# A change to a kernel

A Trainium2 kernel in raw Bass. Each change is traced through the code before it is run; then its result is given, and at the end why.

## The inputs

From the reference program:

~~~python
D_MODEL = 1024
BATCH = 1
SEQ = 256
DEPTH = 1
DEC_BATCH = 1
DEC_SEQ = 1024
PAST_LEN = 512
GRID_W = 64
HEAD_DIM = 64
ATTN_SCALE = HEAD_DIM ** -0.5
EPS = 1e-6
NA_HEADS = 8
NA_WIDTH = NA_HEADS * HEAD_DIM
NA_KH = 8
NA_KW = 16
NA_QCB = 16
NA_KCB = 32
NA_NCB = GRID_W // NA_QCB
WA_Q_HEADS = 8
WA_KV_HEADS = 2
WA_GROUP = WA_Q_HEADS // WA_KV_HEADS
WA_WIDTH = WA_Q_HEADS * HEAD_DIM
WA_KV_WIDTH = WA_KV_HEADS * HEAD_DIM
WINDOW = 128
WA_BLOCK = 128
ROPE_HALF = HEAD_DIM // 2
ROPE_BASE = 10000.0
IN_SPLITS = (NA_WIDTH, NA_WIDTH, NA_WIDTH, NA_WIDTH,
             WA_WIDTH, WA_KV_WIDTH, WA_KV_WIDTH, WA_WIDTH,
             D_MODEL, D_MODEL)
D_IN = 4 * NA_WIDTH + 2 * WA_WIDTH + 2 * WA_KV_WIDTH + 2 * D_MODEL
kernel_name = "hybrid_natten_swa_diffusion_step"
_drawn_inputs = setup_inputs
def setup_inputs(seed: int = 0) -> dict:
    key = jax.random.key(seed)
    ks = jax.random.split(key, 20)
    f32 = jnp.float32
    nrm = lambda k, shp, s: jax.random.normal(k, shp, f32) * s
    return {
        "x_prompt": nrm(ks[0], (BATCH, SEQ, D_MODEL), 1.0),
        "x_sample": nrm(ks[1], (DEC_BATCH, DEC_SEQ, D_MODEL), 1.0),
        "cache_a_k": nrm(ks[2], (DEC_BATCH, DEPTH, PAST_LEN, NA_HEADS, HEAD_DIM), 1.0),
        "cache_a_v": nrm(ks[3], (DEC_BATCH, DEPTH, PAST_LEN, NA_HEADS, HEAD_DIM), 1.0),
        "cache_b_k": nrm(ks[4], (DEC_BATCH, DEPTH, PAST_LEN, WA_KV_HEADS, HEAD_DIM), 1.0),
        "cache_b_v": nrm(ks[5], (DEC_BATCH, DEPTH, PAST_LEN, WA_KV_HEADS, HEAD_DIM), 1.0),
        "c": nrm(ks[6], (DEC_BATCH, D_MODEL), 1.0),
        "c_ctx": nrm(ks[7], (D_MODEL,), 1.0),
        "w_ada": nrm(ks[8], (DEPTH, D_MODEL, 3 * D_MODEL), D_MODEL ** -0.5),
        "b_ada": nrm(ks[9], (DEPTH, 3 * D_MODEL), 0.02),
        "w_in": nrm(ks[10], (DEPTH, D_MODEL, D_IN), D_MODEL ** -0.5),
        "rpb_a": nrm(ks[11], (DEPTH, NA_HEADS, 2 * NA_KH - 1, 2 * NA_KW - 1), 0.1),
        "sink_b": nrm(ks[12], (DEPTH, WA_Q_HEADS), 0.5),
        "w_br_a": nrm(ks[13], (DEPTH, NA_WIDTH, D_MODEL), NA_WIDTH ** -0.5),
        "w_br_b": nrm(ks[14], (DEPTH, WA_WIDTH, D_MODEL), WA_WIDTH ** -0.5),
        "w_out": nrm(ks[15], (DEPTH, D_MODEL, D_MODEL), D_MODEL ** -0.5),
        "final_norm_g": 1.0 + nrm(ks[16], (D_MODEL,), 0.02),
    }
def setup_inputs(seed=0):
    import zlib
    import numpy as np
    out = dict(_drawn_inputs(seed))
    spreads = {}
    factors = {'cache_a_k': 3.364,
     'cache_a_v': 3.015,
     'cache_b_k': 3.808,
     'cache_b_v': 3.406,
     'rpb_a': 64.0,
     'sink_b': 28.856,
     'final_norm_g': 8.197}
    for name, (base, spread) in spreads.items():
        noise = np.random.default_rng([zlib.crc32(name.encode()), seed]).standard_normal(out[name].shape)
        drawn = base * np.exp(spread * noise) if base else spread * noise
        out[name] = __import__('jax').numpy.asarray(drawn.astype(out[name].dtype))
    for name, factor in factors.items():
        out[name] = (out[name] * factor).astype(out[name].dtype)
    return out
~~~

## The kernel

This version passes the check below. Parts that the changes do not touch are left out, as marked.

~~~python
from contextlib import ExitStack
import numpy as np
import concourse.bass as bass
from concourse import mybir
F32 = mybir.dt.float32
F32R = mybir.dt.float32r
ALU = mybir.AluOpType
ACT = mybir.ActivationFunctionType
AX = mybir.AxisListType
P = 128
D = 1024
KD = D // P
LAT, PROMPT = 1024, 256
TOK = LAT + PROMPT
PAST = 512
HD = 64
# ... lines 17 to 28 left out
NB = KR * KC
# ... lines 30 to 34 left out
VH = 10
UNIT = 320
UNITS = TOK // UNIT
GROUPS = [(0, 512), (512, 512), (1024, 256)]
GATE_BLOCKS = 24
GPP = 3
STEPS = 10
# ... lines 42 to 44 left out
def split_mm(eng, out, lhs, rhs, n_k, begun=None):
    for k in range(n_k):
        for i, (a, b) in enumerate(((0, 0), (0, 1), (1, 0))):
            mm = eng.matmul(out, lhs(a, k), rhs(b, k), start=(k == 0 and i == 0), stop=(k == n_k - 1 and i == 2))
            if begun is not None and k == 0 and i == 0:
                mm.then_inc(begun, 1)
    return mm
def split(eng, hi, lo, src, one, hi_sem, hi_value, lo_sem):
    eng.tensor_tensor(hi, src, one[:, :].to_broadcast(list(src.shape)), ALU.mult).then_inc(hi_sem, 1)
    eng.wait_ge(hi_sem, hi_value)
    eng.tensor_tensor(lo, src, hi.bitcast(F32), ALU.subtract).then_inc(lo_sem, 1)
def startup(nc, io, hm, ident, wv, wkb):
    with ExitStack() as ctx:
        def sb(name, shape, dt=F32):
            return ctx.enter_context(nc.sbuf_tensor(name, shape, dt))
        def ps(name, shape):
            return ctx.enter_context(nc.psum_tensor(name, shape, F32))
        def sem(name):
            return nc.alloc_semaphore(name=name)
        XG = [(0, 4), (4, 4), (8, 2)]
        x4, x2 = sb("x4", [P, 2, 4, D]), sb("x2", [P, 2, D])
        wada = sb("wada", [P, 4, D])
        vraw = sb("vraw", [P, 2, VH * HD])
        h32 = sb("h32", [P, 2, 512])
        modrow = wada[0:2, 0:2, :].rearrange("p a b -> p (a b)")
        kraw = wada[:, 3, :]
        ccol = sb("ccol", [P, KD, 2])
        scol = sb("scol", [P, KD, 2])
# ... lines 73 to 79 left out
        one = sb("one", [P, 1])
        mod_ps = ps("mod_ps", [P, 4, 512])
        t_ps = ps("t_ps", [P, 2, 512])
# ... lines 83 to 89 stand in the diff
        sq_done, rms_done, rstd_done, xn_done, xt_done = (
            sem(n) for n in ("sq_done", "rms_done", "rstd_done", "xn_done", "xt_done"))
        h_done, hi_done, lo_done, v_hi, v_lo, k_hi, k_lo = (
# ... lines 93 to 98 stand in the diff
        def _(sp):
            def load_x(g):
                t0, n = XG[g]
# ... lines 102 to 138 stand in the diff
            act.activation(scol[:, :, :], ccol[:, :, :], ACT.Silu).then_inc(silu_done, 1)
            act.wait_ge(eps_set, 1)
            def norms(g):
                t0, n = XG[g]
                act.wait_ge(x_in[g], 16)
                for t in range(n):
                    if t0 + t > 0:
                        act.wait_ge(sq_done, t0 + t)
                    act.activation(junk[:, :], x(g)[:, t, :], ACT.Square, accum_out=ss[:, t0 + t:t0 + t + 1]
                                   ).then_inc(sq_done, 1)
                act.wait_ge(sq_done, t0 + n)
# ... lines 150 to 159 stand in the diff
                if i >= 2:
                    act.wait_ge(lo_done, i - 1)
# ... lines 162 to 164 left out
        @block.tensor
        def _(pe):
# ... lines 167 to 175 stand in the diff
            pe.wait_ge(mod_row, 1)
            for b in range(2 * KD):
                mm = pe.transpose(mod_ps[:, 0, 2 * b:2 * b + 2], modrow[:, b * P:(b + 1) * P], ident[0:2, 0:2])
            mm.then_inc(mod_t, 1)
            for i, (g, k) in enumerate(chunks):
# ... lines 181 to 183 left out
                for t in range(XG[g][1]):
                    mm = pe.transpose(t_ps[:, i % 2, t * P:(t + 1) * P], x(g)[:, t, k * P:(k + 1) * P], ident[:, :])
                mm.then_inc(xt_done, 1)
        @block.vector
        def _(dve):
            def normalise(g):
                t0, n = XG[g]
                dve.wait_ge(rms_done, g + 1)
                dve.reciprocal(rstd[:, t0:t0 + n], rms[:, t0:t0 + n]).then_inc(rstd_done, 1)
                dve.wait_ge(rstd_done, g + 1)
                for t in range(n):
# ... lines 195 to 201 stand in the diff
            dve.wait_ge(small_in, 32)
            for s in range(2):
                dve.tensor_tensor(modc[:, :, s], mod_ps[:, 0, 0:4 * KD].rearrange("p (b s) -> p b s", s=2)[:, :, s],
                                  bcol[:, :], ALU.add).then_inc(mod_c, 1)
            dve.wait_ge(mod_c, 2)
# ... lines 207 to 213 stand in the diff
                dve.tensor_copy(hm[:, 0, k, t0:t0 + n], h32[:, i % 2, 0:n]).then_inc(hi_done, 1)
                dve.wait_ge(hi_done, i + 1)
                dve.tensor_tensor(hm[:, 1, k, t0:t0 + n], h32[:, i % 2, 0:n], hm[:, 0, k, t0:t0 + n].bitcast(F32),
                                  ALU.subtract).then_inc(lo_done, 1)
SWAP16 = [(i + 16) % 32 for i in range(32)]
def values(nc, io, hm, wv, wkb, wq, craw):
    with ExitStack() as ctx:
        def sb(name, shape, dt=F32):
            return ctx.enter_context(nc.sbuf_tensor(name, shape, dt))
        def ps(name, shape):
            return ctx.enter_context(nc.psum_tensor(name, shape, F32))
        def sem(name):
            return nc.alloc_semaphore(name=name)
        vst = sb("vst", [P, 2, VH, 2 * HD], F32R)
        vout = sb("vout", [P, 2, VH * HD])
        kst = sb("kst", [P, 2, TOK], F32R)
        kout = sb("kout", [P, PROMPT])
        cos, sin = sb("cos_v", [P, LAT]), sb("sin_v", [P, LAT])
        raw, swp, rot = sb("raw_v", [P, 512]), sb("swp_v", [P, 512]), sb("rot_v", [P, 512])
# ... lines 233 to 246 stand in the diff
            sem(n) for n in ("k_raw", "k_swp", "k_cos", "k_sin", "k_rot", "kv_hi", "kv_lo", "k_copy", "k_out"))
        block = ctx.enter_context(nc.Block())
        TT = TOK // P
        NU = 2 * TT
        HW = VH * HD // 2
        @block.sync
        def _(sp):
            sp.dma_start(gcc[:, :, :], io["c_col"]).then_inc(small_in, 16)
# ... lines 255 to 260 stand in the diff
            load_gate_weights(1)
            sp.dma_start(craw[:, :], io["w_q"][0]).then_inc(q_in, 16)
            for t in range(TT):
# ... lines 264 to 269 stand in the diff
                if t * P >= LAT:
                    s = t - LAT // P
                    sp.wait_ge(v_copy, 2 * s + 2)
                    sp.dma_start(io["new_av"][s * P:(s + 1) * P, :], vout[:, s, 0:8 * HD]).then_inc(vo_out, 16)
# ... lines 274 to 285 stand in the diff
            sp.wait_ge(g_out, 16)
# ... lines 287 to 297 stand in the diff
                    if k == 0:
                        pe.wait_ge(silu_done, 1)
                    pe.wait_ge(wg_in[k % 2], 16 * (k // 2 + 1))
                    for c in range(2):
# ... lines 302 to 352 stand in the diff
                if g < 2:
                    dve.tensor_tensor(rot[:, :], raw[:, :], cos[:, t0:t0 + n], ALU.mult).then_inc(k_cos, 1)
                    dve.stream_shuffle(swp[:, :], raw[:, :], SWAP16).then_inc(k_swp, 1)
                    dve.wait_ge(k_sin, g + 1)
                    dve.wait_ge(k_cos, g + 1)
                    dve.tensor_tensor(rot[:, :], rot[:, :], swp[:, :], ALU.add).then_inc(k_rot, 1)
                    dve.wait_ge(k_rot, g + 1)
                else:
                    dve.tensor_copy(kout[:, :], rot[:, 0:n]).then_inc(k_copy, 1)
                dve.tensor_copy(kst[:, 0, t0:t0 + n], rot[:, 0:n]).then_inc(k_hi, 1)
# ... lines 363 to 368 stand in the diff
                              ).then_inc(g_row, 1)
def pairs(nc, io, hm, ident, wq, craw, branch):
    A = branch == "a"
    with ExitStack() as ctx:
        def sb(name, shape, dt=F32):
            return ctx.enter_context(nc.sbuf_tensor(f"{name}_{branch}", shape, dt))
        def ps(name, shape):
            return ctx.enter_context(nc.psum_tensor(f"{name}_{branch}", shape, F32))
        def sem(name):
            return nc.alloc_semaphore(name=f"{name}_{branch}")
        wkg = sb("wkg", [P, 2, 2, D], F32R)
        wraw = sb("wraw", [P, D])
# ... lines 381 to 393 left out
        one = sb("one", [P, 1])
# ... lines 395 to 399 left out
        if A:
# ... lines 401 to 404 left out
            kout = sb("kout", [P, PROMPT])
        else:
            band = sb("band", [P, 3, NB])
            cos, sin = sb("cos", [P, LAT]), sb("sin", [P, LAT])
            raw, swp, rot = sb("raw", [P, 512]), sb("swp", [P, 512]), sb("rot", [P, 512])
# ... lines 410 to 418 left out
        PROJ = 2 if A else 1
# ... lines 420 to 434 left out
        w_in, q_in = sem("w_in"), sem("q_in")
        craw_in, w_hi, w_lo = sem("craw_in"), sem("w_hi"), sem("w_lo")
# ... lines 437 to 481 left out
        def _(sp):
            with sp.Fori(0, PAIRS) as p:
# ... lines 484 to 506 left out
                else:
                    kv = p // 2
# ... lines 509 to 576 left out
        def _(pe):
            with pe.Fori(0, PAIRS) as p:
                pe.wait_ge(exp_done, p * 2 * STEPS)
                for n in range(NG):
                    i, g, bank = PROJECTED[n]
                    t0, tn = GROUPS[g]
# ... lines 583 to 587 left out
                    mm = split_mm(pe, s_ps[:, bank, 0:tn], lambda a, k: wt(i, a, k),
                                  lambda b, k: hm[:, b, k, t0:t0 + tn], KD, w_begun if n % 3 == 0 else None)
                    mm.then_inc(proj_done, 1)
                def unit(u):
                    i, t0 = PROJ + u // UNITS, (u % UNITS) * UNIT
                    if u % UNITS == 0:
                        pe.wait_ge(w_lo, p * TILES + i)
                    pe.wait_ge(g_done, p * GPP * UNITS + u)
                    mm = split_mm(pe, d_ps[:, 0:UNIT], lambda a, k: wt(i, a, k),
                                  lambda b, k: hm[:, b, k, t0:t0 + UNIT], KD, w_begun if u % UNITS == 0 else None)
                    mm.then_inc(d_done, 1)
# ... lines 599 to 608 left out
                def scores(s):
# ... lines 610 to 618 left out
                    for t in range(2):
                        if s < 2:
                            mm = score(s, t, s_ps[:, 2 * t, 0:PROMPT], lambda h, r: kk[r, h, LAT:TOK])
                            continue
                        score(s, t, s_ps[:, 2 * t + s % 2, :], lambda h, r: kc[r, h, :])
                        if A:
                            j = (s - 2) % 4
                            mm = score(s, t, near_bank(s, t),
                                       lambda h, r: grid(kk[r, h, :], 4 * t, KR, KC0[j], KC))
                        else:
                            w0 = min(max(s - 3, 0), 5) * P
                            mm = score(s, t, near_bank(s, t), lambda h, r: kk[r, h, w0:w0 + NB])
                    mm.then_inc(s_done, 1)
                def transposes(s, c):
# ... lines 633 to 637 left out
                    for b, (kb, t) in enumerate(chunk_blocks(s)[c]):
                        mm = pe.transpose(t_ps[:, n % 2, b * P:(b + 1) * P], probs_block(s, t, kb), ident[:, :])
                    mm.then_inc(t_done, 1)
                def weighted(s, half):
                    if s == 0:
                        pe.wait_ge(vw_in, (p + 1) * 16 * (17 if A else 2))
                    last_chunk = CHUNKS[s] if half or s < 2 else 2
                    pe.wait_ge(lo_done, p * NCHUNK + CHUNK0[s] + last_chunk)
                    if half == 0:
# ... lines 647 to 650 left out
                    elif half == 0:
# ... lines 652 to 660 left out
                    for n, (v, b0, c0, nb) in enumerate(work):
                        for part in range(2):
                            mm = pe.matmul(o_ps[:, c0 * P:(c0 + nb) * P], v, pt[:, part, b0 * P:(b0 + nb) * P],
                                           start=(half == 0 and n == 0 and part == 0),
                                           stop=((half == 1 or s < 2) and n == len(work) - 1 and part == 1),
                                           skip_group_check=True)
                    mm.then_inc(pvb_done if half else pva_done, 1)
                for s in range(STEPS + 1):
                    if s < STEPS:
# ... lines 670 to 684 stand in the diff
            if A:
                act.dma_start(rowm[:, :, :], io["rowmask"]).then_inc(const_in, 16)
# ... lines 687 to 692 left out
            with act.Fori(0, PAIRS) as p:
                act.wait_ge(craw_in, (p + 1) * 32)
                for h in range(2):
                    r0 = HD * h
                    act.activation(kc[r0:r0 + HD, h, :], craw[r0:r0 + HD, 0:PAST], ACT.Copy,
                                   scale=QSCALE if A else 1.0).then_inc(ckh, 1)
                act.activation(vc[:, :, :, 0:HD],
                               craw[:, PAST:PAST + 4 * CH * HD].rearrange("p (b h c) -> p b h c", h=CH, c=HD),
                               ACT.Copy).then_inc(cvh, 1)
                for n in range(NG):
                    _, g, bank = PROJECTED[n]
                    t0, tn = GROUPS[g]
                    tok, bank = slice(t0, t0 + tn), s_ps[:, bank, 0:tn]
                    act.wait_ge(proj_done, p * NG + n + 1)
                    if A and n < 3:
                        act.activation(tiled(q1[0:HD, 0, tok]), rows(bank[0:HD, :]), ACT.Copy).then_inc(xa, 1)
                        act.wait_ge(xd, p * 9 + 2 * n + 1)
                        act.activation(tiled(q1[0:HD, 1, tok]), rows(bank[HD:P, :]), ACT.Copy).then_inc(xa, 1)
                    elif A:
                        act.activation(kk[0:HD, 0, tok], bank[0:HD, :], ACT.Copy, scale=QSCALE).then_inc(xa, 1)
                    else:
# ... lines 714 to 717 left out
                        act.activation((rot if g == 2 else raw)[:, 0:tn], bank, ACT.Copy, scale=QSCALE).then_inc(r_raw, 1)
# ... lines 719 to 725 left out
                if A:
                    act.wait_ge(ko_done, p + 1)
                    act.dma_start(io["new_ak"][p], kout[:, :]).then_inc(ko_out, 16)
                def high(s, chunks):
                    for c in chunks:
                        n = CHUNK0[s] + c
                        cols = len(chunk_blocks(s)[c]) * P
                        act.wait_ge(t_done, p * NCHUNK + n + 1)
                        if c == 0:
                            act.wait_ge(pva_done, p * STEPS + s)
                        if c == 2:
                            act.wait_ge(pvb_done, p * (STEPS - 2) + s - 2)
                        act.activation(pt[:, 0, c * 512:c * 512 + cols], t_ps[:, n % 2, 0:cols], ACT.Copy
                                       ).then_inc(hi_done, 1)
# ... lines 740 to 757 left out
                def gate(u):
                    act.wait_ge(d_done, p * GPP * UNITS + u + 1)
                    act.wait_ge(g_out[u % 2], (p * (GPP * UNITS // 2) + u // 2) * 16)
                    act.activation(gst[:, u % 2, :], d_ps[:, 0:UNIT], ACT.Copy).then_inc(g_done, 1)
                    if u > 0:
                        gate_out(u - 1)
                def low_half(s):
# ... lines 765 to 768 left out
                    act.wait_ge(o_done, p * STEPS + s)
                    act.activation(otmp[:, :], o_ps[HD:P, 0:2 * P], ACT.Copy).then_inc(ot_done, 1)
# ... lines 771 to 784 stand in the diff
                act.dma_start(io["o_d"][p + base], ost[:, :]).then_inc(o_out, 16)
            act.wait_ge(g_out[0], PAIRS * GPP * UNITS // 2 * 16)
# ... lines 787 to 791 left out
        def _(dve):
# ... lines 793 to 796 left out
            with dve.Fori(0, PAIRS) as p:
                if not A:
                    dve.tensor_copy(nsk[:, :], nsink[:, bass.ds(p * 2, 2)]).then_inc(nsk_done, 1)
                for h in range(2):
                    r0, r1 = HD * h, HD * (1 - h)
                    dve.wait_ge(ckh, p * 2 + h + 1)
                    dve.scalar_tensor_tensor(out=kc[r1:r1 + HD, h, :], in0=craw[r0:r0 + HD, 0:PAST],
                                             scalar=QSCALE if A else 1.0, in1=kc[r0:r0 + HD, h, :].bitcast(F32),
                                             op0=ALU.mult, op1=ALU.subtract).then_inc(c_split, 1)
                dve.wait_ge(cvh, p + 1)
                dve.tensor_tensor(vc[:, :, :, HD:],
                                  craw[:, PAST:PAST + 4 * CH * HD].rearrange("p (b h c) -> p b h c", h=CH, c=HD),
                                  vc[:, :, :, 0:HD].bitcast(F32), ALU.subtract).then_inc(c_split, 1)
                for n in range(NG):
                    _, g, bank = PROJECTED[n]
                    t0, tn = GROUPS[g]
                    tok, bank = slice(t0, t0 + tn), s_ps[:, bank, 0:tn]
                    if A:
                        dve.wait_ge(proj_done, p * NG + n + 1)
                    if A and n < 3:
# ... lines 817 to 819 left out
                        dve.tensor_tensor(tiled(q2[0:HD, tok]), rows(bank[0:HD, :]), tiled(q1[0:HD, 0, tok]).bitcast(F32),
                                          ALU.subtract)
                        dve.wait_ge(xa, p * 9 + 2 * n + 2)
                        dve.wait_ge(xd, p * 9 + 2 * n + 1)
                        dve.tensor_tensor(tiled(q2[HD:P, tok]), rows(bank[HD:P, :]), tiled(q1[HD:P, 1, tok]).bitcast(F32),
                                          ALU.subtract).then_inc(x_used, 1)
                    elif A:
# ... lines 827 to 829 left out
                        if g == 2:
                            dve.wait_ge(ko_out, p * 16)
                            dve.tensor_copy(kout[:, :], bank).then_inc(ko_done, 1)
# ... lines 833 to 838 left out
                    else:
                        dve.wait_ge(r_raw, p * 3 + n + 1)
                        if g < 2:
                            dve.wait_ge(x_used, p * NG + n)
                            dve.tensor_tensor(rot[:, :], raw[:, :], cos[:, tok], ALU.mult).then_inc(r_cos, 1)
                            dve.stream_shuffle(swp[:, :], raw[:, :], SWAP16).then_inc(r_swp, 1)
# ... lines 845 to 848 left out
                            dve.tensor_tensor(rot[:, :], rot[:, :], swp[:, :], ALU.add).then_inc(r_rot, 1)
                            dve.wait_ge(r_rot, p * 2 + g + 1)
                        for h in range(2):
                            dve.tensor_copy(q1[HD:P, h, tok], rot[h * HD:(h + 1) * HD, 0:tn]).then_inc(xd, 1)
# ... lines 853 to 858 left out
                def low(s, chunks):
                    for c in chunks:
                        n = CHUNK0[s] + c
                        cols = len(chunk_blocks(s)[c]) * P
                        dve.wait_ge(hi_done, p * NCHUNK + n + 1)
                        dve.tensor_tensor(pt[:, 1, c * 512:c * 512 + cols], t_ps[:, n % 2, 0:cols],
                                          pt[:, 0, c * 512:c * 512 + cols].bitcast(F32), ALU.subtract).then_inc(lo_done, 1)
# ... lines 866 to 903 left out
                def normalise(s):
                    dve.wait_ge(exp_done, p * 2 * STEPS + 2 * s + 2)
                    if s > 0:
                        dve.wait_ge(p_done, p * 2 * STEPS + 2 * s)
                    if A:
                        dve.reciprocal(rden[:, :], den[:, :]).then_inc(r_done, 1)
                    else:
                        dve.wait_ge(esk_done, p * 2 * STEPS + 2 * s + 2)
                        dve.tensor_tensor(den2[:, :], den[:, :], esk[:, :], ALU.add).then_inc(den_done, 1)
                        dve.wait_ge(den_done, p * STEPS + s + 1)
                        dve.reciprocal(rden[:, :], den2[:, :]).then_inc(r_done, 1)
                    dve.wait_ge(r_done, p * STEPS + s + 1)
                    for t in range(2):
                        dve.tensor_scalar(probs_run(s, t), probs_run(s, t), rden[:, t:t + 1], None, ALU.mult
                                          ).then_inc(p_done, 1)
# ... lines 919 to 947 left out
def finish(nc, io):
    with ExitStack() as ctx:
        def sb(name, shape, dt=F32):
            return ctx.enter_context(nc.sbuf_tensor(f"{name}_f", shape, dt))
        def sem(name):
            return nc.alloc_semaphore(name=f"{name}_f")
        CT = 256
# ... lines 955 to 957 left out
        wb = sb("wb", [P, 2, KD, D], F32R)
        wo = sb("wo", [P, 2, KD, D], F32R)
# ... lines 960 to 962 left out
        tp = sb("tp", [P, 2, 2, CT])
        mg = sb("mg", [P, 2, KD, CT], F32R)
        x, y = sb("x", [P, 2, D]), sb("y", [P, 2, D])
        gate, gain = sb("gate", [P, D]), sb("gain", [P, D])
# ... lines 967 to 969 left out
        y_ps = ctx.enter_context(nc.psum_tensor("y_ps", [P, 2, D], F32))
        w_in = [sem(f"w_in{s}") for s in range(4)]
        w_hi, w_lo_dve, w_lo_pool = sem("w_hi"), sem("w_lo_dve"), sem("w_lo_pool")
# ... lines 973 to 975 left out
        sig_done, b_done, b_prod, summed, mg_hi, mg_lo = (
            sem(n) for n in ("sig", "b_done", "b_prod", "summed", "mg_hi", "mg_lo"))
# ... lines 978 to 981 left out
        block = ctx.enter_context(nc.Block())
        WT = 2 * KD
# ... lines 984 to 990 stand in the diff
            w = wb if m < KD else wo
            return w[:, 0, m % KD, :], w[:, 1, m % KD, :]
        def wait_split(eng, m):
            if m in DVE_TILES:
                eng.wait_ge(w_lo_dve, DVE_TILES.index(m) + 1)
            else:
                eng.wait_ge(w_lo_pool, POOL_TILES.index(m) + 1)
# ... lines 998 to 1003 left out
        def _(sp):
            def load_w(m):
# ... lines 1006 to 1008 left out
                sp.dma_start(raw_w(m), src).then_inc(w_in[m % 4], 16)
# ... lines 1010 to 1030 left out
            def body(i, first, last):
                for j in range(GSLOTS, KD):
                    if first:
# ... lines 1034 to 1036 left out
                if first:
                    load_w(WT - 2)
                    load_w(WT - 1)
                    sp.dma_start(gain[:, :], io["gain"].to_broadcast([P, D])).then_inc(gain_in, 16)
                if not last:
                    load_oz(i + 1, 0)
                    load_oz(i + 1, 1)
# ... lines 1044 to 1051 stand in the diff
                stream = io["gate_d"][bass.ds(i // (LAT // CT), 1), :].to_broadcast([P, D])
                if not first:
                    sp.wait_ge(gated, i * 4)
                sp.dma_start(gate[:, :], stream).then_inc(gate_in, 16)
# ... lines 1056 to 1068 left out
        def _(act):
# ... lines 1070 to 1072 left out
            def high(m):
                act.wait_ge(w_in[m % 4], (m // 4 + 1) * 16)
                act.activation(parts(m)[0], raw_w(m), ACT.Copy).then_inc(w_hi, 1)
# ... lines 1076 to 1080 left out
            high(0)
            silu(0, 2)
            silu(0, 3)
            high(1)
            high(2)
            act.wait_ge(eps_set, 1)
            def body(i, first, last):
                sigmoid(i, 0)
# ... lines 1089 to 1099 stand in the diff
                for e in range(2):
                    act.wait_ge(res, i * 4 + 2 * e + 2)
                    act.activation(x[:, e, :], y[:, e, :], ACT.Square, accum_out=ss[:, e:e + 1]).then_inc(sq_done, 1)
                    act.wait_ge(sq_done, i * 2 + e + 1)
                    if not first:
                        act.wait_ge(r_done, i * 2 + e - 1)
                    act.activation(rms[:, e:e + 1], ss[:, e:e + 1], ACT.Sqrt, bias=epsc[:, 0:1], scale=1.0 / D
# ... lines 1107 to 1109 left out
        def _(pool):
            def og_low(i, n):
# ... lines 1112 to 1117 stand in the diff
            def body(i, first, last):
                for j in range(KD):
                    pool.wait_ge(b_prod, (i * KD + j) * 2 + 2)
                    pool.tensor_tensor(tp[:, j % 2, 0, :], tp[:, j % 2, 0, :], tp[:, j % 2, 1, :], ALU.add
                                       ).then_inc(summed, 1)
                    pool.wait_ge(mg_hi, i * KD + j + 1)
# ... lines 1124 to 1134 stand in the diff
            turns(pool, body)
        @block.tensor
        def _(pe):
            def body(i, first, last):
                for j in range(KD):
                    if first:
                        wait_split(pe, j)
                    for br in range(2):
                        if j == 0:
                            pe.wait_ge(og_lo, i * PIECES + 2 * br + 2)
                        if not (first and j < 2):
                            pe.wait_ge(b_prod, 2 * (i * KD + j - 2) + br + 1)
                        split_mm(pe, b_ps[:, j % 2, br, 0:CT],
                                 lambda a, k: wb[:, a, j, (4 * br + k) * P:(4 * br + k + 1) * P],
                                 lambda b, k: og[:, b, 4 * br + k, :], 4).then_inc(b_done, 1)
                for e in range(2):
                    for n in range(2):
                        if not first:
                            pe.wait_ge(gated, i * 4 + 2 * e + n - 3)
                        for k in range(KD):
                            if e == 0 and n == 0:
                                pe.wait_ge(mg_lo, i * KD + k + 1)
                                if first:
                                    wait_split(pe, KD + k)
                            for q, (a, b) in enumerate(((0, 0), (0, 1), (1, 0))):
                                mm = pe.matmul(y_ps[:, e, n * 512:(n + 1) * 512], mg[:, a, k, e * P:(e + 1) * P],
                                               wo[:, b, k, n * 512:(n + 1) * 512],
                                               start=(k == 0 and q == 0), stop=(k == KD - 1 and q == 2))
                        mm.then_inc(y_mm, 1)
            turns(pe, body)
        @block.vector
        def _(dve):
# ... lines 1167 to 1173 left out
                dve.tensor_copy(og[:, 0, 2 * n:2 * n + 2, :], oz[:, n % 2, 0, :, :]).then_inc(og_hi, 1)
            def low(m):
# ... lines 1176 to 1181 stand in the diff
            gate_o(0, 2)
            gate_o(0, 3)
            low(1)
            low(2)
            def body(i, first, last):
                for j in range(KD):
                    dve.wait_ge(sig_done, i * KD + j + 1)
                    if not (first and j < 2):
                        dve.wait_ge(mg_lo, i * KD + j - 1)
                    for br in range(2):
                        dve.wait_ge(b_done, (i * KD + j) * 2 + br + 1)
# ... lines 1193 to 1201 stand in the diff
                if first:
                    dve.wait_ge(gain_in, 16)
                dve.wait_ge(gate_in, (i + 1) * 16)
                for e in range(2):
                    dve.wait_ge(x_in[e], (i + 1) * 16)
                    if not first:
                        dve.wait_ge(y_out[e], i * 16)
                    for n in range(2):
                        half = slice(n * 512, (n + 1) * 512)
                        dve.wait_ge(y_mm, i * 4 + 2 * e + n + 1)
                        dve.tensor_tensor(y[:, e, half], y_ps[:, e, half], gate[:, half], ALU.mult).then_inc(gated, 1)
                        dve.wait_ge(gated, i * 4 + 2 * e + n + 1)
                        dve.tensor_tensor(y[:, e, half], y[:, e, half], x[:, e, half], ALU.add).then_inc(res, 1)
# ... lines 1215 to 1220 left out
def build(nc, io):
    before = nc.snapshot_sems()
    with ExitStack() as ctx:
        hm = ctx.enter_context(nc.sbuf_tensor("h", [P, 2, KD, TOK], F32R))
        ident = ctx.enter_context(nc.sbuf_tensor("ident_sb", [P, P], F32))
        wq = ctx.enter_context(nc.sbuf_tensor("wq", [P, 2, D], F32R))
        craw = ctx.enter_context(nc.sbuf_tensor("craw", [P, D], F32))
        with ExitStack() as first:
            wv = first.enter_context(nc.sbuf_tensor("wv", [P, 2, KD, VH * HD], F32R))
            wkb = first.enter_context(nc.sbuf_tensor("wkb", [P, 2, D], F32R))
            startup(nc, io, hm, ident, wv, wkb)
            values(nc, io, hm, wv, wkb, wq, craw)
        pairs(nc, io, hm, ident, wq, craw, "a")
        nc.clear_and_free_semaphores(nc.allocated_since(before))
        nc.all_engine_barrier()
        pairs(nc, io, hm, ident, wq, craw, "b")
    finish(nc, io)
def constants():
# ... lines 1239 to 1254 left out
    half = HD // 2
# ... lines 1256 to 1303 left out
    io = {}
# ... lines 1305 to 1307 left out
        io[name] = nc.dram_tensor(name, shape, F32, kind="Internal").ap()
    for name, shape in OUTS.items():
        io[name] = nc.dram_tensor(name, shape, F32, kind="ExternalOutput").ap()
# ... lines 1311 to 1317 left out
~~~

## The check

Each version is built for the chip and then run in the instruction-level simulator with its race detector on. The run must end, and the outputs must be finite and agree with the reference within bounds. A version can fail by a data race, a semaphore race, a deadlock, NaN or inf, wrong values, a read of memory that it has not written, or a refusal by the build. The simulator fills memory that was never written with NaN and refuses most reads of bytes that still belong to an earlier tile. The race detector takes semaphore waits and drains, with what follows from them, as order. Queue order serves between TensorE's matmuls and transposes, except in the row-tile case below; on another engine it does not order a compute instruction's write after an earlier compute instruction's read, whatever the distance. It also counts as data races, when nothing orders them, two engines on one PSUM bank and 32-partition quadrant, reads included; two matmuls from different row tiles of one tiling mode into one bank and quadrant; and two Pool instructions in which different Q7 cores both read or both write the same 16 partitions, the cores being counted from each operand's start partition. A wait on an engine's compute instruction covers its earlier compute instructions. Most reads of SBUF or PSUM bytes last written under another tensor's name are refused, padding included.

## Change 1, to the kernel above

~~~diff
--- before.py
+++ after.py
@@ -83,7 +83,7 @@
         junk = ps("junk", [P, D])
         small_in, ident_in, kraw_in, eps_set = sem("small_in"), sem("ident_in"), sem("kraw_in"), sem("eps_set")
         x_in = [sem(f"x_in{g}") for g in range(3)]
-        wada_in = [sem(f"wada_in{i}") for i in range(4)]
+        wada_in = [sem(f"wada_in{i}") for i in range(8)]
         vraw_in = [sem(f"vraw_in{i}") for i in range(2)]
         silu_done, wada_used, mod_row, mod_t, mod_c, mod_ready = (
             sem(n) for n in ("silu_done", "wada_used", "mod_row", "mod_t", "mod_c", "mod_ready"))
@@ -93,6 +93,8 @@
             sem(n) for n in ("h_done", "hi_done", "lo_done", "v_hi", "v_lo", "k_hi", "k_lo"))
         block = ctx.enter_context(nc.Block())
         chunks = [(g, k) for g in range(3) for k in range(KD)]
+        def wslot(i):
+            return wada[:, i % 8, :] if i % 8 < 4 else x4[:, 1, i % 8 - 4, :]
         def x(g):
             return x4[:, g, :, :] if g < 2 else x2
         @block.sync
@@ -102,37 +104,37 @@
                 sp.dma_start(x(g)[:, :, :], io["x"][t0 * P:(t0 + n) * P, :].rearrange("(t p) d -> p t d", p=P)
                              ).then_inc(x_in[g], 16)
             def load_wada(i):
-                if i >= 4:
-                    sp.wait_ge(wada_used, i - 3)
+                if i >= 8:
+                    sp.wait_ge(wada_used, i - 7)
                 k, half = i // 2, i % 2
-                sp.dma_start(wada[:, i % 4, :], io["w_ada"][k * P:(k + 1) * P, half * D:(half + 1) * D]
-                             ).then_inc(wada_in[i % 4], 16)
+                sp.dma_start(wslot(i), io["w_ada"][k * P:(k + 1) * P, half * D:(half + 1) * D]
+                             ).then_inc(wada_in[i % 8], 16)
             sp.dma_start(ccol[:, :, :], io["c_col"]).then_inc(small_in, 16)
             sp.dma_start(bcol[:, :], io["b_col"]).then_inc(small_in, 16)
             for i in range(2 * KD):
                 load_wada(i)
-                if i == KD:
+                if i == 10:
                     load_x(0)
             sp.dma_start(ident[:, :], io["ident"]).then_inc(ident_in, 16)
+            sp.wait_ge(wada_used, 2 * KD)
             load_x(1)
+            sp.dma_start(kraw, io["w_kb"]).then_inc(kraw_in, 16)
             for k in range(KD):
                 if k >= 2:
                     sp.wait_ge(v_lo, k - 1)
                 sp.dma_start(vraw[:, k % 2, :], io["w_v"][:, k, :]).then_inc(vraw_in[k % 2], 16)
                 if k == 2:
                     load_x(2)
-            sp.wait_ge(wada_used, 2 * KD)
-            sp.dma_start(kraw, io["w_kb"]).then_inc(kraw_in, 16)
         @block.gpsimd
         def _(pool):
             pool.memset(epsc[:, :], EPS).then_inc(eps_set, 1)
             pool.memset(one[:, :], 1.0).then_inc(eps_set, 1)
             pool.wait_ge(eps_set, 2)
+            pool.wait_ge(kraw_in, 16)
+            split(pool, wkb[:, 0, :], wkb[:, 1, :], kraw, one, k_hi, 1, k_lo)
             for k in range(KD):
                 pool.wait_ge(vraw_in[k % 2], 16 * (k // 2 + 1))
                 split(pool, wv[:, 0, k, :], wv[:, 1, k, :], vraw[:, k % 2, :], one, v_hi, k + 1, v_lo)
-            pool.wait_ge(kraw_in, 16)
-            split(pool, wkb[:, 0, :], wkb[:, 1, :], kraw, one, k_hi, 1, k_lo)
         @block.scalar
         def _(act):
             act.wait_ge(small_in, 32)
@@ -150,10 +152,11 @@
                 act.activation(rms[:, t0:t0 + n], ss[:, t0:t0 + n], ACT.Sqrt, bias=epsc[:, 0:1], scale=1.0 / D
                                ).then_inc(rms_done, 1)
             norms(0)
-            norms(1)
             act.wait_ge(mod_ready, 1)
             for i, (g, k) in enumerate(chunks):
-                if i == KD + 2:
+                if i == 4:
+                    norms(1)
+                if i == KD + 4:
                     norms(2)
                 n, stream = XG[g][1] * P, int(g == 2)
                 act.wait_ge(xt_done, i + 1)
@@ -167,9 +170,9 @@
             pe.wait_ge(silu_done, 1)
             for i in range(2 * KD):
                 k, half = i // 2, i % 2
-                pe.wait_ge(wada_in[i % 4], 16 * (i // 4 + 1))
+                pe.wait_ge(wada_in[i % 8], 16 * (i // 8 + 1))
                 for c in range(2):
-                    mm = pe.matmul(mod_ps[0:2, 2 * half + c, :], scol[:, k, :], wada[:, i % 4, c * 512:(c + 1) * 512],
+                    mm = pe.matmul(mod_ps[0:2, 2 * half + c, :], scol[:, k, :], wslot(i)[:, c * 512:(c + 1) * 512],
                                    start=(k == 0), stop=(k == KD - 1))
                 mm.then_inc(wada_used, 1)
             pe.wait_ge(ident_in, 16)
@@ -195,7 +198,6 @@
                     dve.tensor_scalar(x(g)[:, t, :], x(g)[:, t, :], rstd[:, t0 + t:t0 + t + 1], None, ALU.mult
                                       ).then_inc(xn_done, 1)
             normalise(0)
-            normalise(1)
             dve.wait_ge(wada_used, 2 * KD)
             dve.tensor_copy(modrow, mod_ps[0:2, :, :].rearrange("p a b -> p (a b)")).then_inc(mod_row, 1)
             dve.wait_ge(mod_t, 1)
@@ -207,7 +209,9 @@
             dve.tensor_copy(modf[:, 0:KD, :], modc[:, 0:KD, :]).then_inc(mod_c, 1)
             dve.tensor_scalar(modf[:, KD:, :], modc[:, KD:, :], 1.0, None, ALU.add).then_inc(mod_ready, 1)
             for i, (g, k) in enumerate(chunks):
-                if i == KD + 2:
+                if i == 4:
+                    normalise(1)
+                if i == KD + 4:
                     normalise(2)
                 t0, n = XG[g][0] * P, XG[g][1] * P
                 dve.wait_ge(h_done, i + 1)
@@ -233,14 +237,15 @@
         wgate = sb("wgate", [P, 2, D])
         gcc, gsc = sb("gcc", [P, KD, 2]), sb("gsc", [P, KD, 2])
         gb, grow = sb("gb", [2, D]), sb("grow", [2, D])
-        v_ps = ps("v_ps", [P, 4, 512])
+        v_ps = ps("v_ps", [P, 3, 512])
+        k_ps = ps("k_ps", [P, 3, 512])
         g_ps = ps("g_ps", [P, 2, 512])
         one = sb("one_v", [P, 1])
         ones_set, q_in, q_hi, q_lo = sem("v_ones"), sem("v_q_in"), sem("v_q_hi"), sem("v_q_lo")
         small_in, table_in, silu_done = sem("v_small_in"), sem("v_table_in"), sem("v_silu")
         wg_in = [sem(f"wg_in{i}") for i in range(2)]
         wg_used, g_row, g_out = sem("wg_used"), sem("g_row"), sem("g_out")
-        mm_done, v_hi, v_lo, v_copy = sem("v_mm"), sem("v_hi2"), sem("v_lo2"), sem("v_copy")
+        mm_done, k_mm, v_hi, v_lo, v_copy = sem("v_mm"), sem("v_k_mm"), sem("v_hi2"), sem("v_lo2"), sem("v_copy")
         v_out = [sem(f"v_out{i}") for i in range(2)]
         vo_out = sem("vo_out")
         k_raw, k_swp, k_cos, k_sin, k_rot, k_hi, k_lo, k_copy, k_out = (
@@ -255,6 +260,14 @@
             sp.dma_start(gb[:, :], io["b_gate"].to_broadcast([2, D])).then_inc(small_in, 16)
             sp.dma_start(cos[:, :], io["cos"]).then_inc(table_in, 16)
             sp.dma_start(sin[:, :], io["sin"]).then_inc(table_in, 16)
+            def store_k():
+                sp.wait_ge(k_copy, 1)
+                sp.dma_start(io["new_bk"], kout[:, :]).then_inc(k_out, 16)
+                sp.wait_ge(k_lo, 3)
+                for part in range(2):
+                    for kv in range(2):
+                        sp.dma_start(io["kb_d"][kv, part], kst[kv * HD:(kv + 1) * HD, part, :].bitcast(F32)
+                                     ).then_inc(k_out, 16)
             def load_gate_weights(k):
                 sp.dma_start(wgate[:, k % 2, :], io["w_ada"][k * P:(k + 1) * P, 2 * D:3 * D]).then_inc(wg_in[k % 2], 16)
             load_gate_weights(0)
@@ -264,6 +277,8 @@
                 sp.wait_ge(v_lo, 2 * t + 2)
                 sp.dma_start(io["v_d"][t * P:(t + 1) * P, :], vst[:, t % 2, :, :].rearrange("p h c -> p (h c)").bitcast(F32)
                              ).then_inc(v_out[t % 2], 16)
+                if t == 2:
+                    store_k()
                 if 2 <= t < KD:
                     sp.wait_ge(wg_used, t - 1)
                     load_gate_weights(t)
@@ -274,12 +289,6 @@
                     sp.dma_start(io["new_bv"][s * P:(s + 1) * P, :], vout[:, s, 8 * HD:]).then_inc(vo_out, 16)
             sp.wait_ge(g_row, 1)
             sp.dma_start(io["gate_d"], grow[:, :]).then_inc(g_out, 16)
-            sp.wait_ge(k_copy, 1)
-            sp.dma_start(io["new_bk"], kout[:, :]).then_inc(k_out, 16)
-            sp.wait_ge(k_lo, 3)
-            for part in range(2):
-                for kv in range(2):
-                    sp.dma_start(io["kb_d"][kv, part], kst[kv * HD:(kv + 1) * HD, part, :].bitcast(F32)).then_inc(k_out, 16)
             sp.wait_ge(v_out[0], 16 * (TT // 2))
             sp.wait_ge(v_out[1], 16 * (TT // 2))
             sp.wait_ge(vo_out, 64)
@@ -287,11 +296,14 @@
             sp.wait_ge(k_out, 80)
         @block.tensor
         def _(pe):
+            for g, (t0, n) in enumerate(GROUPS):
+                split_mm(pe, k_ps[:, g, 0:n], lambda a, k: wkb[:, a, k * P:(k + 1) * P],
+                         lambda b, k: hm[:, b, k, t0:t0 + n], KD).then_inc(k_mm, 1)
             for u in range(NU):
                 t, n = u // 2, u % 2
-                if u >= 4:
-                    pe.wait_ge(v_lo, u - 3)
-                split_mm(pe, v_ps[:, u % 4, 0:HW], lambda a, k: hm[:, a, k, t * P:(t + 1) * P],
+                if u >= 3:
+                    pe.wait_ge(v_lo, u - 2)
+                split_mm(pe, v_ps[:, u % 3, 0:HW], lambda a, k: hm[:, a, k, t * P:(t + 1) * P],
                          lambda b, k: wv[:, b, k, n * HW:(n + 1) * HW], KD).then_inc(mm_done, 1)
                 if n == 0 and 2 <= t < KD + 2:
                     k = t - 2
@@ -302,51 +314,37 @@
                         mm = pe.matmul(g_ps[0:2, c, :], gsc[:, k, :], wgate[:, k % 2, c * 512:(c + 1) * 512],
                                        start=(k == 0), stop=(k == KD - 1))
                     mm.then_inc(wg_used, 1)
-            for g, (t0, n) in enumerate(GROUPS):
-                u = NU + g
-                pe.wait_ge(v_lo, u - 3)
-                split_mm(pe, v_ps[:, u % 4, 0:n], lambda a, k: wkb[:, a, k * P:(k + 1) * P],
-                         lambda b, k: hm[:, b, k, t0:t0 + n], KD).then_inc(mm_done, 1)
         @block.scalar
         def _(act):
             act.wait_ge(small_in, 32)
             act.activation(gsc[:, :, :], gcc[:, :, :], ACT.Silu).then_inc(silu_done, 1)
+            for g, (t0, n) in enumerate(GROUPS):
+                act.wait_ge(k_mm, g + 1)
+                if g > 0:
+                    act.wait_ge(k_lo, g)
+                act.activation((rot if g == 2 else raw)[:, 0:n], k_ps[:, g, 0:n], ACT.Copy).then_inc(k_raw, 1)
             for u in range(NU):
                 t, n = u // 2, u % 2
                 act.wait_ge(mm_done, u + 1)
                 if t >= 2 and n == 0:
                     act.wait_ge(v_out[t % 2], 16 * (t // 2))
                 if t * P >= LAT:
-                    act.activation(vout[:, t - LAT // P, n * HW:(n + 1) * HW], v_ps[:, u % 4, 0:HW], ACT.Copy
+                    act.activation(vout[:, t - LAT // P, n * HW:(n + 1) * HW], v_ps[:, u % 3, 0:HW], ACT.Copy
                                    ).then_inc(v_copy, 1)
                 act.activation(vst[:, t % 2, 5 * n:5 * n + 5, 0:HD],
-                               v_ps[:, u % 4, 0:HW].rearrange("p (h c) -> p h c", c=HD), ACT.Copy).then_inc(v_hi, 1)
-            for g, (t0, n) in enumerate(GROUPS):
-                act.wait_ge(mm_done, NU + g + 1)
-                if g == 1:
-                    act.wait_ge(k_lo, 1)
-                if g == 2:
-                    act.wait_ge(k_lo, 2)
-                act.activation((rot if g == 2 else raw)[:, 0:n], v_ps[:, (NU + g) % 4, 0:n], ACT.Copy).then_inc(k_raw, 1)
+                               v_ps[:, u % 3, 0:HW].rearrange("p (h c) -> p h c", c=HD), ACT.Copy).then_inc(v_hi, 1)
         @block.gpsimd
         def _(pool):
             pool.memset(one[:, :], 1.0).then_inc(ones_set, 1)
             pool.wait_ge(ones_set, 1)
-            pool.wait_ge(q_in, 16)
-            split(pool, wq[:, 0, :], wq[:, 1, :], craw[:, :], one, q_hi, 1, q_lo)
             pool.wait_ge(table_in, 32)
             for g, (t0, n) in enumerate(GROUPS[:2]):
                 pool.wait_ge(k_swp, g + 1)
                 pool.tensor_tensor(swp[:, :], swp[:, :], sin[:, t0:t0 + n], ALU.mult).then_inc(k_sin, 1)
+            pool.wait_ge(q_in, 16)
+            split(pool, wq[:, 0, :], wq[:, 1, :], craw[:, :], one, q_hi, 1, q_lo)
         @block.vector
         def _(dve):
-            for u in range(NU):
-                t, n = u // 2, u % 2
-                hi = vst[:, t % 2, 5 * n:5 * n + 5, 0:HD]
-                dve.wait_ge(v_hi, u + 1)
-                dve.tensor_tensor(vst[:, t % 2, 5 * n:5 * n + 5, HD:],
-                                  v_ps[:, u % 4, 0:HW].rearrange("p (h c) -> p h c", c=HD), hi.bitcast(F32),
-                                  ALU.subtract).then_inc(v_lo, 1)
             dve.wait_ge(table_in, 32)
             for g, (t0, n) in enumerate(GROUPS):
                 dve.wait_ge(k_raw, g + 1)
@@ -363,6 +361,13 @@
                 dve.wait_ge(k_hi, g + 1)
                 dve.tensor_tensor(kst[:, 1, t0:t0 + n], rot[:, 0:n], kst[:, 0, t0:t0 + n].bitcast(F32), ALU.subtract
                                   ).then_inc(k_lo, 1)
+            for u in range(NU):
+                t, n = u // 2, u % 2
+                hi = vst[:, t % 2, 5 * n:5 * n + 5, 0:HD]
+                dve.wait_ge(v_hi, u + 1)
+                dve.tensor_tensor(vst[:, t % 2, 5 * n:5 * n + 5, HD:],
+                                  v_ps[:, u % 3, 0:HW].rearrange("p (h c) -> p h c", c=HD), hi.bitcast(F32),
+                                  ALU.subtract).then_inc(v_lo, 1)
             dve.wait_ge(small_in, 32)
             dve.wait_ge(wg_used, KD)
             dve.tensor_tensor(grow[:, :], g_ps[0:2, :, :].rearrange("p a b -> p (a b)"), gb[:, :], ALU.add
@@ -670,15 +675,16 @@
                         scores(s)
                     if s >= 4:
                         weighted(s - 2, 1)
+                    if s == STEPS:
+                        unit(s)
                     if s > 0:
                         for c in range(min(2, CHUNKS[s - 1])):
                             transposes(s - 1, c)
-                    unit(s)
+                    unit(s if s < STEPS else s + 1)
                     if s > 0:
                         for c in range(2, CHUNKS[s - 1]):
                             transposes(s - 1, c)
                         weighted(s - 1, 0)
-                unit(STEPS + 1)
                 weighted(STEPS - 1, 1)
         @block.scalar
         def _(act):
@@ -771,14 +777,15 @@
                 for s in range(STEPS + 1):
                     if s >= 2:
                         low_half(s - 2)
+                    if s == STEPS:
+                        gate(s)
                     if s > 0:
                         high(s - 1, range(min(2, CHUNKS[s - 1])))
                     if s < STEPS:
                         exps(s)
-                    gate(s)
+                    gate(s if s < STEPS else s + 1)
                     if s > 0:
                         high(s - 1, range(2, CHUNKS[s - 1]))
-                gate(STEPS + 1)
                 gate_out(STEPS + 1)
                 low_half(STEPS - 1)
                 act.wait_ge(o_done, (p + 1) * STEPS)
@@ -984,7 +991,7 @@
         DVE_TILES = [m for m in range(WT) if m < KD or m % 2 == 0]
         POOL_TILES = [m for m in range(WT) if m not in DVE_TILES]
         AHEAD = 3
-        EXTRA = [[3], [4], [5], [6], [7, 8], [9, 10], [11, 12], [13, 14, 15]]
+        EXTRA = [[3], [4], [5], [6], [7], [8, 9], [10, 11], [12, 13], [14, 15]]
         def raw_w(m):
             return (x, y)[m % 4 // 2][:, m % 2, :]
         def parts(m):
@@ -1044,8 +1051,7 @@
                 for e in range(2):
                     src = io["x"][bass.ds(i * CT + e * P, P), :]
                     if first:
-                        wait_split(sp, WT - 1 - e)
-                        wait_split(sp, WT - 3 - e)
+                        wait_split(sp, WT - 4 + e)
                     else:
                         sp.wait_ge(sq_done, i * 2 + e - 1)
                     sp.dma_start(x[:, e, :], src).then_inc(x_in[e], 16)
@@ -1089,11 +1095,14 @@
                 for j in range(KD):
                     if j + 1 < KD:
                         sigmoid(i, j + 1)
-                    act.wait_ge(summed, i * KD + j + 1)
-                    act.activation(mg[:, 0, j, :], tp[:, j % 2, 0, :], ACT.Copy).then_inc(mg_hi, 1)
                     if first:
                         for m in EXTRA[j]:
                             high(m)
+                    act.wait_ge(summed, i * KD + j + 1)
+                    act.activation(mg[:, 0, j, :], tp[:, j % 2, 0, :], ACT.Copy).then_inc(mg_hi, 1)
+                if first:
+                    for m in EXTRA[KD]:
+                        high(m)
                 if not last:
                     for n in range(PIECES):
                         silu(i + 1, n)
@@ -1112,6 +1121,12 @@
                 pool.wait_ge(og_hi, i * PIECES + n + 1)
                 pool.tensor_tensor(og[:, 1, 2 * n:2 * n + 2, :], oz[:, n % 2, 0, :, :],
                                    og[:, 0, 2 * n:2 * n + 2, :].bitcast(F32), ALU.subtract).then_inc(og_lo, 1)
+            def lows(j):
+                for m in EXTRA[j]:
+                    if m in POOL_TILES:
+                        pool.wait_ge(w_hi, m + 1)
+                        hi, lo = parts(m)
+                        pool.tensor_tensor(lo, raw_w(m), hi.bitcast(F32), ALU.subtract).then_inc(w_lo_pool, 1)
             pool.memset(epsc[:, :], EPS).then_inc(eps_set, 1)
             for n in range(PIECES):
                 og_low(0, n)
@@ -1124,11 +1139,9 @@
                     pool.tensor_tensor(mg[:, 1, j, :], tp[:, j % 2, 0, :], mg[:, 0, j, :].bitcast(F32), ALU.subtract
                                        ).then_inc(mg_lo, 1)
                     if first:
-                        for m in EXTRA[j]:
-                            if m in POOL_TILES:
-                                pool.wait_ge(w_hi, m + 1)
-                                hi, lo = parts(m)
-                                pool.tensor_tensor(lo, raw_w(m), hi.bitcast(F32), ALU.subtract).then_inc(w_lo_pool, 1)
+                        lows(j)
+                if first:
+                    lows(KD)
                 if not last:
                     for n in range(PIECES):
                         og_low(i + 1, n)
@@ -1176,6 +1189,10 @@
                 dve.wait_ge(w_hi, m + 1)
                 hi, lo = parts(m)
                 dve.tensor_tensor(lo, raw_w(m), hi.bitcast(F32), ALU.subtract).then_inc(w_lo_dve, 1)
+            def lows(j):
+                for m in EXTRA[j]:
+                    if m in DVE_TILES:
+                        low(m)
             gate_o(0, 0)
             gate_o(0, 1)
             low(0)
@@ -1193,9 +1210,9 @@
                         dve.tensor_tensor(tp[:, j % 2, br, :], b_ps[:, j % 2, br, 0:CT], gt[:, j % GSLOTS, br, :], ALU.mult
                                           ).then_inc(b_prod, 1)
                     if first:
-                        for m in EXTRA[j]:
-                            if m in DVE_TILES:
-                                low(m)
+                        lows(j)
+                if first:
+                    lows(KD)
                 if not last:
                     for n in range(PIECES):
                         gate_o(i + 1, n)
~~~

### Trace

1. Hunks in order.
 - startup: `wada_in` 4 to 8; `wslot(i)` uses `wada` for slots 0-3 and `x4[:, 1, 0..3, :]` for 4-7; `load_x(0)` at i==10; `load_x(1)` and `kraw` after `wada_used` 16; Pool splits `kraw` first; `norms(1)`/`normalise(1)` go to i==4, group 2 to i==12.
 - values: `v_ps` 3 banks, new `k_ps` 3 banks, new `k_mm`; K work goes ahead of V on PE, ACT, DVE; Pool does the sine before the `wq` split; `store_k()` at t==2.
 - pairs: `unit(10)`/`gate(10)` precede chunks 0-1 of step 9, `unit(11)`/`gate(11)` follow them.
 - finish: `EXTRA` has 9 lists; `high(m)` precedes `summed`; `x` loads wait for tiles 12 and 13; `lows` on Pool and DVE, with a tail call `lows(KD)`.

2. Startup slots. Trip i=8 waits `wada_used` >= 1, the release of slot 0. i=12 waits 5, which tile 4 in `x4[:,1,0]` posts. i=15 waits 8, tile 7. PE waits `wada_in[i % 8]` for 16, then 32. The second DMA on each semaphore follows PE's passing of the first, so no two in flight share one. No increment ambiguity.

3. Does group 1 of x overwrite weights still in use? `sp.wait_ge(wada_used, 2 * KD)` stands before `load_x(1)`; the count 16 is PE's last tile and covers earlier matmuls. `kraw` is `wada[:, 3, :]`, last used by i=11, under the same wait. `modrow` is slots 0 and 1, written by DVE after 16 as well. `x4[:,0]`, loaded at i==10, is no weight slot. All separate.

4. Can the first matmuls stall? PE needs `silu_done`, ACT needs `small_in` 32, both first on SP. SP at i=8 then gets its count. SP's V loop waits `v_lo` 1 at k=2; Pool first needs `kraw_in`, issued before the loop, then tile 0. No cycle.

5. `norms(1)` at i==4. ACT at i=3 needs `xt_done` 4 and `lo_done` 2, from DVE trips 0 and 1. Then `norms(1)` needs `x_in[1]` and ACT's own `sq_done` 4..8. DVE does trips 0-3, then `normalise(1)` waits `rms_done` 2. ACT's chunk 4 needs `lo_done` 3, from DVE trip 2, already past. PE needs group 1 at chunk 8, after both. `norms(2)` at 12 precedes chunk 16. The counts `rms_done` 1,2,3 and `xn_done` 4,8,10 keep their order. PE's own waits are left out; they already had to be per group for group 2. DVE's scaling of x(1) follows `rms_done`, itself behind `sq_done` 8, so ACT's reads are over. `junk` is guarded by `sq_done`.

6. PSUM in values: 3 + 3 + 2 banks = 8, the Trainium skill's count in its PSUM page. Each `k_ps[:, g, 0:n]` is at most 512 fp32, one bank.

7. K chain by hand. g=0: PE posts `k_mm` 1, ACT writes `raw`, DVE writes `rot` and `swp`, Pool waits `k_swp` 1 and posts `k_sin` 1, DVE adds after `k_sin` and `k_cos`, then `k_hi`, `k_lo` 1. g=1: ACT waits `k_lo` 1 before overwriting `raw`; DVE's `k_raw` 2 therefore implies `k_lo` 1, which orders the new writes of `rot` and `swp` after the old reads. g=2: ACT writes `rot` after `k_lo` 2; DVE copies `kout` and the splits follow. Every operand has a writer.

8. V with three banks. u=3 waits `v_lo` 1, u=4 waits 2, u=19 waits 17, the DVE read of u=16 in bank 1. DVE reads after `v_hi`, which follows both ACT reads of that bank. So PE's write follows all readers, and ACT and DVE never meet in a bank.

9. Does SP block on `store_k`? At t=2 it has passed `v_lo` 6, which DVE posts after its whole K loop, so `k_copy` 1 and `k_lo` 3 hold. One store plus four give 80, the final wait. `load_gate_weights(2)` waits `wg_used` 1, posted by PE at u=4. Pool's `wq` split waits only `q_in`; `craw` is loaded ahead of the loop.

10. Pairs tail. PE: weighted(8,1), unit(10), transposes(9, 0-1), unit(11), the rest. ACT: low_half(8), gate(10), high(9, 0-1), gate(11), the rest. unit(10) waits `g_done` 10 from gate(9); unit(11) waits 11 from gate(10). gate(10) waits `d_done` 11 and `g_out[0]` at 5 stores: gate_out(8) was issued in gate(9). gate(11) needs gate_out(9), issued in gate(10). `d_ps` remains alternated by `d_done`/`g_done`. high(9, c=0) waits `pva_done` 9 from weighted(8,0). No cycle. Does some wait use `d_done` 12 to cover weighted(9,0)? The printed ACT end still waits `o_done` (p+1)*STEPS; other waits are left out and cannot be judged.

11. Finish, tile counts. DVE tiles: 0-8, 10, 12, 14; Pool: 9, 11, 13, 15. ACT issues 3,4,5,6,7,(8,9),(10,11),(12,13),(14,15), so `w_hi` m+1 is tile m. `raw_w(m)` shares a slot with m-4. high(8), high(9) at j=5 need lows 4 and 5, at DVE j=1, 2. high(12) at j=7 needs low(8), DVE j=5; high(13) needs Pool's 9 after `mg_lo` of j=5, which needs ACT's `mg_hi` of j=5, already past. high(14), high(15) need 10 and 11 from j=6. Closed.

12. Are PE and SP starved? PE tile 7 is split at DVE j=4, before PE's j=7 depends on it. SP's loads of tiles up to 13 sit before or among gate loads in left-out lines. Even tile 13 ahead of gate 7 needs only Pool j=5, while `sigmoid(7)` is ACT's j=6. Load 14 and 15 are issued before the x waits.

13. The dropped waits: formerly x_in also implied tiles 14 and 15. Tile 12 is `x[:, 0]`, 13 is `x[:, 1]`; `wait_split(sp, WT - 4 + e)` names exactly these, and each low follows `w_hi`, covering ACT's read. Tiles 14 and 15 lie in `y[:, 0]` and `y[:, 1]`. DVE writes `y` with `gated`; is Pool's read of 15, or DVE's own read of 14, ordered before? DVE waits `y_mm` 1 first, and PE posts it only after `wait_split(pe, KD + k)` for k up to 7, tiles 8 to 15. That closes both.

14. Weighing: no fault follows from the printed lines. The riskiest new access is the first write of `y` over raw tiles 14 and 15, closed by `wait_split(pe, KD + k)` ahead of `y_mm`; next is `load_x(1)` over weight slots, closed by `wada_used` 16. The residue is left-out waits in pairs and finish. The forecast is a pass.

Verdict before the run: it passes the check (chance of passing: 87 in 100).

### Result

The version passed the check.

## Why change 1 passed

A near version failed with a data race:

~~~text
RaceCondition: Single-core race (core 0)
WRITE(x_f) without proper synchronization with prior op READ(x_f) which is DVE instruction #1436, but this WRITE is only synchronized with DVE instructions through #1435. The current op is SDMA packets on HWDGE queue of SP (qSPDynamicHW) engines 0,1,2,3,4,5,6,7,8,9,10,11,12,13,14,15 (#253 on engine 0).
Prior Instruction I-7827 : DVE TensorTensor wait:S[w_hi_f]>=13 out=[dt.float32r@wo_f_set+12288:[[16384, 128], [1, 1024]]] in=[dt.float32@x_f_set:[[2048, 128], [1, 1024]], dt.float32@wo_f_set+4096:[[16384, 128], [1, 1024]]] op=AluOpType.subtract  update:S[w_lo_dve_f]++1
[cut]
~~~

From that version to this one:

~~~diff
--- before.py
+++ after.py
@@ -1052,6 +1052,5 @@
                     src = io["x"][bass.ds(i * CT + e * P, P), :]
                     if first:
-                        wait_split(sp, WT - 1 - e)
-                        wait_split(sp, WT - 3 - e)
+                        wait_split(sp, WT - 4 + e)
                     else:
                         sp.wait_ge(sq_done, i * 2 + e - 1)
~~~

Likeliest break: SP's first load of `io["x"]` into `x[:, e, :]`. By `raw_w`, `x[:, 0]` still holds raw tile 12 and `x[:, 1]` tile 13. `wait_split(sp, WT - 4 + e)` names exactly those: tile 12's low part on DVE, tile 13's on Pool.

The near version waited for tiles 15 and 13 before `x[:, 0]`, both Pool tiles. Its message names the DVE subtract with `w_hi_f>=13`, reading `x_f` at offset 0 and writing `wo_f` at 12288 = 8192 + 4 * 1024. That is `low(12)`. The x DMA was ordered only after the DVE instruction before it.

The same two waits stood in the passing kernel. There `EXTRA` put tile 12 at j=6 and tile 15 at j=7. Pool's tile 15 came after its j=7 `b_prod` wait, and DVE posts those increments after `low(12)`. With `[12, 13]` at j=7, `low(12)` follows the last `b_prod`, so Pool's progress no longer implies it. The deciding rule is the check's: semaphore waits and what follows from them are order. The Trainium skill's overview likewise calls unsynced concurrent access to the same memory a real hazard.

On a chip. No chip run of this version is shown, and a pass in the simulator leaves that open.

The trace in hindsight. The forecast was right. Step 13 decided it: it mapped tiles 12 and 13 to `x[:, 0]` and `x[:, 1]` and matched the new wait to them. It did not work out why the former waits would fail under the new `EXTRA`, and step 14 ranked the `y` writes above this access, where the near run broke. Step 5 on PE's per-group waits, step 10 on other `d_done` waits and step 12 on SP's load order rested on left-out lines; the pass settles those for the simulator.

To carry over. When work on tiles moves to a later slot in a loop, recheck every wait that covered a buffer only through another engine's progress, and match each overwrite to the last reader of that exact slot.
